# A change to a kernel

A Trainium2 kernel in raw Bass. Each change is traced through the code before it is run; then its result is given, and at the end why.

## The inputs

From the reference program:

~~~python
D_MODEL = 1024
BATCH = 1
SEQ = 512
DEPTH = 1
CHUNK = 64
CONV_DIM = D_MODEL // 2
CONV_WIDTH = 31
N_HEADS = 8
HEAD_DIM = 64
ATT_DIM = N_HEADS * HEAD_DIM
QBLOCK = 128
D_FF = ((8 * D_MODEL + 3 * 256 - 1) // (3 * 256)) * 256
EPS = 1e-6
IN_COLS = 2 * CONV_DIM + 3 * ATT_DIM + 2 * D_MODEL
MOBA_HEADS = D_MODEL // 128
MOBA_WIDTH = MOBA_HEADS * HEAD_DIM
DIFF_HEADS = D_MODEL // 256
DIFF_QK_WIDTH = DIFF_HEADS * 2 * HEAD_DIM
DIFF_VDIM = 2 * HEAD_DIM
DIFF_WIDTH = DIFF_HEADS * DIFF_VDIM
MIX_WIDTH = MOBA_WIDTH + DIFF_WIDTH
IN_WIDTH = 4 * MOBA_WIDTH + 2 * DIFF_QK_WIDTH + 2 * DIFF_WIDTH
MOBA_BLOCK = 256
MOBA_TOPK = 3
MOBA_QCHUNK = 32
DIFF_QBLOCK = 128
NORM_EPS = 1e-6
NEG_INF = -1e30
_drawn_inputs = setup_inputs
def setup_inputs(seed=0):
    out = dict(first_inputs(seed))
    for name, value in second_inputs(seed + 1).items():
        if name != "x":
            out[name + "_2"] = value
    return out
def setup_inputs(seed=0):
    import zlib
    import numpy as np
    out = dict(_drawn_inputs(seed))
    spreads = {}
    factors = {'conv_ln_b': 4.366,
     'b_conv_branch': 2.746,
     'norm_g_2': 7.524,
     'moba_q_norm_2': 8.0,
     'moba_k_norm_2': 8.0,
     'diff_q_norm_2': 8.0,
     'diff_k_norm_2': 8.0,
     'lambda_q1_2': 8.0,
     'lambda_k1_2': 6.279,
     'lambda_q2_2': 5.84,
     'lambda_k2_2': 8.0,
     'diff_subln_2': 8.0}
    for name, (base, spread) in spreads.items():
        noise = np.random.default_rng([zlib.crc32(name.encode()), seed]).standard_normal(out[name].shape)
        drawn = base * np.exp(spread * noise) if base else spread * noise
        out[name] = __import__('jax').numpy.asarray(drawn.astype(out[name].dtype))
    for name, factor in factors.items():
        out[name] = (out[name] * factor).astype(out[name].dtype)
    return out
~~~

## The kernel

This version passes the check below. Parts that the changes do not touch are left out, as marked.

~~~python
from contextlib import ExitStack
import numpy as np
import concourse.bass as bass
from concourse import mybir
F32 = mybir.dt.float32
F32R = mybir.dt.float32r
BF16 = mybir.dt.bfloat16
ALU = mybir.AluOpType
ACT = mybir.ActivationFunctionType
AX = mybir.AxisListType
P = 128
T = 512
D = 1024
KC = D // P
TB = T // P
CONV = 512
CC = CONV // P
# ... lines 18 to 21 left out
EPS = 1.0e-6
# ... lines 23 to 31 left out
VEC = {}
# ... lines 33 to 39 left out
class Steps:
    def __init__(self, eng, sem):
        self.eng, self.sem, self.base, self.k, self.i, self.per = eng, sem, 0, 0, None, 0
    def do(self, instruction):
        instruction.then_inc(self.sem, 1)
        self.k += 1
        return instruction
    def wait(self, back=0):
        n = self.base + self.k - back
        self.eng.wait_ge(self.sem, n if self.i is None else self.i * self.per + n)
# ... lines 50 to 53 left out
    def leave(self, rounds):
        assert self.k == self.per, f"{self.sem}: {self.k} steps in a round, not {self.per}"
        self.base += self.per * (self.first + rounds)
        self.i, self.k = None, 0
def two_layer_block(nc, xT, vecs, wstream, outT):
    with ExitStack() as ctx:
        at = {}
        top = [-(-nc.sbuf_base // 128) * 128]
        def place(name, shape, dt, offset=None):
            size = int(np.prod(shape[1:])) * (2 if dt == BF16 else 4)
            if offset is None:
                offset = top[0]
                top[0] += -(-size // 128) * 128
            at[name] = offset
            return nc.alloc_sbuf_tensor_at(name, shape, dt, offset=offset)
        def sem(name):
            return ctx.enter_context(nc.semaphore(name))
        ones = place("ones", [P, P], F32)
        ident = place("ident", [P, P], F32)
        head_sel = place("head_sel", [P, 62], F32)
# ... lines 74 to 82 stand in the diff
        b_hi = place("b_hi", [P, KC, T], F32R)
        b_lo = place("b_lo", [P, KC, T], F32R)
        w_raw = place("w_raw", [P, 4, UNIT], F32)
        w_hi = place("w_hi", [P, 2, UNIT], F32R)
        w_lo = place("w_lo", [P, 2, UNIT], F32R)
        vec = place("vec", [P, NVEC], F32)
        ident_bf = place("ident_bf", [P, P], BF16)
        mask_bf = place("mask_bf", [P, P], BF16)
        tri = place("tri", [P, P], F32R)
        neg_ones = place("neg_ones", [P, P], F32R)
        scale_row = place("scale_row", [P, T], F32)
        lam_prod = place("lam_prod", [P, 2, 64], F32, at["vec"] + 4 * VEC["conv_w"])
        arena = top[0]
        limit = nc.sbuf_usable_end
        def arena_map(start=arena):
            pos = [start]
            def put(name, shape, dt):
                size = int(np.prod(shape[1:])) * (2 if dt == BF16 else 4)
                t = place(name, shape, dt, pos[0])
# ... lines 102 to 105 left out
        g_lo8 = place("g_lo8", [P, KC, T], F32, at["resid"])
# ... lines 107 to 151 left out
        put = arena_map(at["a_hi"])
# ... lines 153 to 156 left out
        r_exp3 = put("r_exp3", [P, TB, P], F32)
        put = arena_map()
        y_qk = put("y_qk", [P, 16, T], F32)
        v2_tok = put("v2_tok", [P, TB, 2 * CONV], F32)
        dist = put("dist", [P, T], F32)
        second = arena_map(at["dist"] + 4 * T)
        bias_h = place("bias_h", [P, T], F32, at["vec"] + 4 * VEC["lambdas"])
        assert at["bias_h"] + 4 * T <= at["scale_row"]
        att2 = second("att2", [P, 2, T], F32)
# ... lines 166 to 168 left out
        k2_lo = second("k2_lo", [P, T], F32R)
        v2_hi = second("v2_hi", [P, TB, P + 64], F32R)
        v2_lo = second("v2_lo", [P, TB, P + 64], F32R)
        s2 = second("s2", [P, 2, 1280], F32)
# ... lines 173 to 180 stand in the diff
        sel_t = place("sel_t", [P, 16, P], F32R, at["b_lo"] + 4 * 16 * P)
        put = arena_map(at["att2"])
        sq_q = put("sq_q", [P, 16, T], F32)
        put = arena_map(at["pt_hi"])
# ... lines 185 to 188 left out
        out_sb = place("out_sb", [P, KC, T], F32, at["y_qk"])
        ps = ctx.enter_context(nc.psum_tensor("ps", [P, 8, 512], F32))
        psf = ps[:, :, :].rearrange("p b n -> p (b n)")
        gain_loaded, vec_loaded, x_again = sem("gain_loaded"), sem("vec_loaded"), sem("x_again")
        x_loaded = [sem(f"x_loaded{n}") for n in range(KC)]
        half_loaded, half_hi, half_lo = sem("half_loaded"), sem("half_hi"), sem("half_lo")
        raw_loaded = [sem(f"raw_loaded{n}") for n in range(4)]
        hi_ready, lo_ready, units_done = sem("hi_ready"), sem("lo_ready"), sem("units_done")
        consts = sem("consts")
        tile_drained, conv_tiles, m1_ready, att_tiles = sem("tile_drained"), sem("conv_tiles"), sem("m1_ready"), sem("att_tiles")
        split_hi, split_lo = sem("split_hi"), sem("split_lo")
        sq_ready, acc_ready, stat_ready, var_ready, std_ready = (
            sem("sq_ready"), sem("acc_ready"), sem("stat_ready"), sem("var_ready"), sem("std_ready"))
        rexp_ready, row_ready, row_copied = sem("rexp_ready"), sem("row_ready"), sem("row_copied")
        sig_ready = sem("sig_ready")
        vec_step, act_step, pool_step = sem("vec_step"), sem("act_step"), sem("pool_step")
        stage_hi, stage_lo, vstage_hi, vstage_lo = sem("stage_hi"), sem("stage_lo"), sem("vstage_hi"), sem("vstage_lo")
        z_ready, ln_ready, sp_ready = sem("z_ready"), sem("ln_ready"), sem("sp_ready")
        sph_ready, spl_ready, r_ready = sem("sph_ready"), sem("spl_ready"), sem("r_ready")
        pah_ready, pal_ready, lo_clamped = sem("pah_ready"), sem("pal_ready"), sem("lo_clamped")
        av_ready, att_hi_done, att_drained = sem("av_ready"), sem("att_hi_done"), sem("att_drained")
        taps_done, mean_ready, conv_y, ln_var, ln_root = (
            sem("taps_done"), sem("mean_ready"), sem("conv_y"), sem("ln_var"), sem("ln_root"))
        conv_clamped, conv_sig, conv_act = sem("conv_clamped"), sem("conv_sig"), sem("conv_act")
        x_new, sel_ready, dist_ready = sem("x_new"), sem("sel_ready"), sem("dist_ready")
        ssq_ready, rows_var, rows_std, rows_ready = sem("ssq_ready"), sem("rows_var"), sem("rows_std"), sem("rows_ready")
# ... lines 215 to 222 stand in the diff
        out_read, raw_copied, dsq_ready, dss_ready, dvar_ready, drs_ready, d_final, att2_final, mixed_ready = (
            sem("out_read"), sem("raw_copied"), sem("dsq_ready"), sem("dss_ready"), sem("dvar_ready"),
            sem("drs_ready"), sem("d_final"), sem("att2_final"), sem("mixed_ready"))
        pool_held, gap_zeroed = sem("pool_held"), sem("gap_zeroed")
        stored = sem("stored")
        block = ctx.enter_context(nc.Block())
        def col(name, j=0, n=1):
            if isinstance(j, int):
                return vec[:, VEC[name] + j:VEC[name] + j + n]
            return vec[:, bass.ds(j + VEC[name], n)]
        def chunk(buf, j):
            if isinstance(j, int):
                return buf[:, j, :]
            return buf[:, bass.ds(j, 1), :].rearrange("p a n -> p (a n)")
        HEADS = 8
        Z_COL = (0, 512, 1024, 896)
# ... lines 239 to 247 left out
        LN_SQ = (q_raw[:, 0, :], k_raw[:, 0, :], q_raw[:, 1, :], k_raw[:, 1, :])
        ln_v, ln_t, ln_y = q_raw[:, 0, :], q_raw[:, 1, :], k_raw[:, 0, :]
        CONV_E = (q_raw[:, 0, :], q_raw[:, 1, :], k_raw[:, 1, :], k_raw[:, 0, :])
        S_COL = (896, 1024, 512, 0)
        P_COL = (0, 512, 1024, 896)
        CONSTS = 14
        OUT_BANK, PT_BANK, S_BANK, GATE_BANK = 0, 1, 4, 7
        W2_BANKS = (7, 5, 0, 1, 2, 3, 4, 6)
        def is_diff(c):
            return c % 2 == 0
        def chunk_of(c):
            return (4 if is_diff(c) else 0) + c // 2
        def tq_of(c, head=0):
# ... lines 261 to 271 stand in the diff
            def load_x(c):
                sp_eng.dma_start(resid[:, c, :], xT[:, c, :]).then_inc(x_loaded[c], 16)
            sp_eng.dma_start(vec[:, 0:KC], vecs[:, 0:KC]).then_inc(gain_loaded, 16)
            load_x(0)
# ... lines 276 to 301 left out
        def _(pe):
            def products(out, s_hi, s_lo, m_hi, m_lo, first=False, last=False):
                pe.matmul(out, s_hi, m_hi, start=first, stop=False, skip_group_check=True)
                pe.matmul(out, s_hi, m_lo, start=False, stop=False, skip_group_check=True)
                return pe.matmul(out, s_lo, m_hi, start=False, stop=last, skip_group_check=True)
            def unit_tile(n, slot, bank, m_hi, m_lo, chunks=KC, at_chunk=0, first=True, last=True, fresh=None, late=None, middle=None):
                pe.wait_ge(lo_ready, n + 1)
                for c in range(chunks):
# ... lines 310 to 316 left out
                    mm = products(ps[:, bank, :], w_hi[:, slot, w], w_lo[:, slot, w],
# ... lines 318 to 325 left out
            def total(acc, n):
                pe.wait_ge(acc_ready, n)
                for b in range(TB):
                    mm = pe.matmul(ps[:, 6, b:b + 1], acc[:, 0, b * P:(b + 1) * P], ones[:, 0:1],
# ... lines 330 to 334 left out
            def first_four(u0, t0, m_hi, m_lo, x_hi, x_lo, fresh):
# ... lines 336 to 338 left out
                def piece(k, c):
                    mm = products(ps[:, FIRST_BANKS[k], :], *weights(k, c), m_hi[:, c, :], m_lo[:, c, :],
# ... lines 341 to 353 left out
            def spread(r_exp, q):
                pe.wait_ge(rexp_ready, q + 1)
                for b in range(TB):
                    mm = pe.matmul(ps[:, 7, b * P:(b + 1) * P], r_exp[:, b, :], ident[:, :], start=True, stop=True)
                mm.then_inc(row_ready, 1)
            def token_tiles(u0):
                for u in range(4):
                    pe.wait_ge(lo_ready, u0 + u + 1)
                    for kk in range(2):
                        c = 2 * u + kk
                        for b in range(TB):
                            tok = slice(b * P, (b + 1) * P)
                            w = slice(kk * 512, (kk + 1) * 512)
                            mm = products(ps[:, b, :], a_hi[:, c, tok], a_lo[:, c, tok],
# ... lines 368 to 370 left out
            for c in range(KC):
# ... lines 372 to 375 left out
                mm = products(ps[:, 0, :], w_hi[:, 0, w], w_lo[:, 0, w], a_hi[:, c, :], a_lo[:, c, :],
# ... lines 377 to 386 left out
            def scores(h):
                c, rows = h // 2, slice(64 * (h % 2), 64 * (h % 2) + 64)
# ... lines 389 to 395 left out
                for o in Z_COL:
                    mm = pe.matmul(z[:, o:o + P], ident_bf[:, :], mask_bf[:, :], start=False, stop=False, skip_group_check=True)
                mm.then_inc(z_ready, 1)
            def suffix_sums(h):
# ... lines 400 to 405 left out
                for j in range(TB):
                    for j2 in range(j + 1, TB):
                        o = Z_COL[j] + (j2 - j) * P
                        width = (TB - j2) * P
                        for parts in (sp_hi, sp_lo):
                            mm = pe.matmul(z[:, o:o + width], neg_ones[:, :], parts[:, Z_COL[j2]:Z_COL[j2] + width],
                                           start=False, stop=False, skip_group_check=True)
                mm.then_inc(r_ready, 1)
            def weighted_values(h):
# ... lines 415 to 424 left out
                for j in range(TB):
                    w = slice(Z_COL[j], Z_COL[j] + (TB - j) * P)
                    mm = products(ps[:, 7, j * P:T], v_hi[:, j, :], v_lo[:, j, :], pa_hi[:, w], pa_lo[:, w], first=j == 0)
# ... lines 428 to 437 left out
            def half_tile(n, side, bank, m_hi, m_lo, at_chunk, chunks=range(CC)):
                for c in chunks:
                    w = slice((side * CC + c) * P, (side * CC + c + 1) * P)
                    mm = products(ps[:, bank, :], w_hi[:, n % 2, w], w_lo[:, n % 2, w], m_hi[:, at_chunk + c, :], m_lo[:, at_chunk + c, :],
# ... lines 442 to 451 left out
            def conv_mean():
                pe.wait_ge(taps_done, 1)
                pe.wait_ge(tile_drained, CREDIT + T_G + 6)
                for c in range(CC):
                    mm = pe.matmul(ps[:, 0, :], ones[:, :], conv_acc[:, c, :], start=c == 0, stop=c == CC - 1)
                mm.then_inc(mean_ready, 1)
            def conv_square_sum():
                pe.wait_ge(att_drained, 1)
                for c in range(CC):
                    pe.wait_ge(sq_ready, KC + c + 1)
                    mm = pe.matmul(ps[:, 7, :], ones[:, :], LN_SQ[c], start=c == 0, stop=c == CC - 1)
# ... lines 463 to 547 left out
            for j in range(16):
                pe.wait_ge(sq_ready, 5 * KC + CC + j + 1)
                mm = pe.matmul(ps[0:32, 4, :], head_sel[:, 30 - 2 * j:62 - 2 * j], sq_q[:, j, :],
                               start=j == 0, stop=j == 15)
            mm.then_inc(ssq_ready, 1)
            def value_piece(u0, n, rows=False):
# ... lines 554 to 556 left out
                w = slice(kk * 512, (kk + 1) * 512)
                for b in range(TB):
                    tok = slice(b * P, (b + 1) * P)
                    mm = products(ps[:, b, :], a_hi[:, n, tok], a_lo[:, n, tok], w_hi[:, u % 2, w], w_lo[:, u % 2, w],
                                  first=n == 0, last=n == KC - 1)
                    if kk and b == TB - 1:
                        mm.then_inc(units_done, 1)
                    if rows:
                        norm_row(4 * n + b)
            def norm_row(n):
                if n >= 2:
                    pe.wait_ge(nb_used, n - 1)
                j, bank = NORM_ORDER[n], 6 + n % 2
# ... lines 570 to 576 stand in the diff
                if hd:
                    pe.wait_ge(s2_biased, 4 * hd)
                for b in (3, 2, 0, 1):
                    o = S_BANK * 512 + S_COL[b]
                    width = (b + 1) * P
                    tok = slice(b * P, (b + 1) * P)
                    mm = products(psf[:, o:o + width], q2_hi[rows, tok], q2_lo[rows, tok],
                                  k2_hi[rows, 0:width], k2_lo[rows, 0:width], first=b != 0)
# ... lines 585 to 591 stand in the diff
                    for b in range(j, TB):
                        src = S_COL[b] + j * P
                        o = PT_BANK * 512 + P_COL[j] + (b - j) * P
                        mm = pe.transpose(psf[:, o:o + P], s2[:, head, src:src + P], ident[:, :])
# ... lines 596 to 615 stand in the diff
                    pe.wait_ge(lo_ready, U_G2 + c + 1)
                for k in range(4 * half, 4 * half + 4):
                    w = slice(k * P, (k + 1) * P)
                    mm = products(ps[:, GATE_BANK, :], w_hi[:, c % 2, w], w_lo[:, c % 2, w], a_hi[:, k, :], a_lo[:, k, :],
                                  first=k == 0)
                if half:
# ... lines 622 to 628 stand in the diff
                    j = W2_ORDER[n]
                    w = slice(j * P, (j + 1) * P)
                    mm = products(ps[:, W2_BANKS[t], :], w_hi[:, t % 2, w], w_lo[:, t % 2, w], b_hi[:, j, :], b_lo[:, j, :],
                                  first=n == 0, last=n == KC - 1)
                if last == KC:
                    mm.then_inc(units_done, 1)
# ... lines 635 to 641 left out
            for n in range(KC):
                value_piece(U_V2 + 4, n, rows=n < 4)
# ... lines 644 to 651 left out
            for c in range(0, KC, 2):
                more = c + 2 < KC
# ... lines 654 to 657 left out
                if more:
# ... lines 659 to 661 left out
                if more:
# ... lines 663 to 665 left out
                if not more:
# ... lines 667 to 670 left out
                if more:
                    gate_half(c + 2, 0)
                    scores2(c + 3, 0)
                else:
# ... lines 675 to 686 stand in the diff
        @block.scalar
        def _(act):
            A = Steps(act, act_step)
            def split_weights(n4, k, width=UNIT):
# ... lines 691 to 693 left out
                act.activation(w_hi[:, k % 2, 0:width], w_raw[:, k, 0:width], ACT.Copy).then_inc(hi_ready, 1)
            def ahead(n4, k, width=UNIT):
                split_weights(n4 if k < 2 else n4 + 1, (k + 2) % 4, width)
            def std(q):
                act.wait_ge(var_ready, q + 1)
                act.activation(ncol[:, 0, :], ps[:, 6, TB:2 * TB], ACT.Sqrt).then_inc(std_ready, 1)
            def split_first(u, k, hi):
                act.wait_ge(raw_loaded[k], (u // 4 + 1) * 16)
                act.activation(hi, w_raw[:, k, :], ACT.Copy).then_inc(hi_ready, 1)
            def split_next(u, k):
                act.wait_ge(raw_loaded[k], (u // 4 + 2) * 16)
                act.wait_ge(units_done, u + k + 1)
                act.activation(w_hi[:, k, :], w_raw[:, k, :], ACT.Copy).then_inc(hi_ready, 1)
            def row(q, dst):
                act.wait_ge(row_ready, q + 1)
                act.activation(dst[:, :], ps[:, 7, :], ACT.Copy).then_inc(row_copied, 1)
# ... lines 710 to 774 left out
            def head_out(h):
                rows = slice(64 * (h % 2), 64 * (h % 2) + 64)
# ... lines 777 to 931 left out
            def square_q(j, k):
                act.wait_ge(tile_drained, j + (CREDIT + T_Q2 + 1))
                act.activation(chunk(sq_q, j), chunk(y_qk, j), ACT.Square).then_inc(sq_ready, 1)
# ... lines 935 to 948 left out
            def stage_qk2(c):
                act.wait_ge(nb_used, 2 * c + 2)
                if c:
                    act.wait_ge(s2_ready, 2 * c)
                j = chunk_of(c)
                act.activation(q2_hi[:, :], y_qk[:, j, :], ACT.Copy).then_inc(qk2_hi, 1)
# ... lines 955 to 971 stand in the diff
                act.wait_ge(pt_ready, tq + 1)
                if tq:
                    act.wait_ge(av2_ready, tq)
                act.activation(pt_hi[:, :], psf[:, PT_BANK * 512:PT_BANK * 512 + 1280], ACT.Copy).then_inc(pth_ready, 1)
            def gate_sigmoid(c):
                e = gate_e[:, chunk_of(c), :]
                act.wait_ge(gate_clamped, c + 1)
                A.do(act.activation(e, e, ACT.Exp, scale=-1.0))
                A.wait()
                A.do(act.activation(e, e, ACT.Ln, bias=1.0))
                A.wait()
                act.activation(e, e, ACT.Exp, scale=-1.0).then_inc(gate_sig, 1)
            def square_out(c):
                act.wait_ge(raw_copied, c // 2 + 1)
# ... lines 986 to 999 stand in the diff
            split_unit(U_V2 + 2)
            act.wait_ge(rows_ready, 1)
            act.wait_ge(rows_zeroed, 2)
            act.activation(rows_hi[0:32, :], ps[0:32, 5, :], ACT.Copy).then_inc(rows_hi_ready, 1)
            act.preload_act_table_set("natural_log_exp_and_others")
            for n in (3, 4, 5):
                split_unit(U_V2 + n)
            stage_v2(0)
            stage_qk2(0)
            split_unit(U_V2 + 6)
            split_unit(U_V2 + 7)
            split_unit(U_G2)
            exponentials(0, 0)
            exponentials(0, 1)
            stage_qk2(1)
            for c in range(0, KC, 2):
                more = c + 2 < KC
# ... lines 1017 to 1019 left out
                if c:
                    exponentials(c, 1)
                    gate_sigmoid(c - 1)
                    stage_v2(c)
# ... lines 1024 to 1026 left out
                if more:
# ... lines 1028 to 1030 left out
                stage_v2(c + 1)
# ... lines 1032 to 1035 left out
                if more:
# ... lines 1037 to 1048 left out
        def _(dve):
            V = Steps(dve, vec_step)
            def ts(out, in0, s1, op0, s2_=None, op1=None):
                if op1 is None:
                    return dve.tensor_scalar(out, in0, s1, None, op0)
                return dve.tensor_scalar(out, in0, s1, s2_, op0, op1)
            def tt(out, in0, in1, op):
                return dve.tensor_tensor(out, in0, in1, op)
# ... lines 1057 to 1089 left out
            def add_square(sq, n_sq, c):
                dve.wait_ge(sq_ready, n_sq + c + 1)
                V.wait()
                add = V.do if c < KC - 1 else (lambda x: x.then_inc(acc_ready, 1))
# ... lines 1094 to 1112 left out
            def some_taps(first, last):
                for n in range(first, last):
                    c, k = n // TAPS, n % TAPS
                    src, w = u_pad[:, c, k:k + T], col("conv_w", n)
# ... lines 1117 to 1130 left out
            def glu_drain(n):
                dst = glu_b if n % 2 else glu_a
# ... lines 1133 to 1136 left out
            def qk_drain(n):
                dst = k_raw if n % 2 else q_raw
                drain(dst[:, n // 2, :], None, U_QK + n, QK_BANKS[n % 2])
            def gate_drain(g):
                dst = g_lo8[:, g, :] if g < KC else g_hi8[:, g - KC, :]
# ... lines 1142 to 1159 left out
            def head_low(h):
                rows = slice(64 * (h % 2), 64 * (h % 2) + 64)
# ... lines 1162 to 1296 left out
            def new_residual(q, src, sq, n_sq, gain_post, gain_next, dst_hi, dst_lo, n_hi, r_exp):
# ... lines 1298 to 1303 left out
                for c in range(KC):
                    V.do(tt(src[:, c, :], src[:, c, :], ps[:, 7, :], ALU.mult))
                    V.wait()
                    dve.scalar_tensor_tensor(out=resid[:, c, :], in0=src[:, c, :], scalar=col(gain_post, c),
                                             in1=resid[:, c, :], op0=ALU.mult, op1=ALU.add).then_inc(x_new, 1)
# ... lines 1309 to 1318 left out
            def up_pairs(i, banks):
                for kk in range(2):
# ... lines 1321 to 1324 left out
                    dve.wait_ge(tile_drained, i * 4 + (CREDIT + T_UP + 2 * kk + 2))
                    tt(up_h[:, kk, :], up_u[:, kk, :], up_s[:, kk, :], ALU.mult).then_inc(x_new, 1)
                    dve.wait_ge(split_hi, i * 2 + (3 * KC + CC + kk + 1))
                    low(chunk(h_lo, j), up_h[:, kk, :], chunk(h_hi, j)).then_inc(split_lo, 1)
# ... lines 1329 to 1336 stand in the diff
            V.wait()
            V.do(ts(small[:, 4:5], small[:, 4:5], -LAMBDA_INIT, ALU.add))
            copy_tiles(ffo, sq_f, 3 * KC + CC)
            new_residual(3, ffo, sq_f2, 4 * KC + CC, "g_ffn_post", "g_2", a_hi, a_lo, 3 * KC + CC + FC, r_exp3)
            for k in range(4):
                drain(y_qk[:, k, :], None, U_Q2 + k, FIRST_BANKS[k])
            with dve.Fori(1, 4) as i:
                for k in range(4):
                    drain(chunk(y_qk, i * 4 + k), None, i * 4 + (U_Q2 + k), k)
            dve.wait_ge(ssq_ready, 1)
            rows_v, rows_u = ps[0:32, 5, :], ps[0:32, 4, :]
            ts(rows_v, rows_u, 1.0 / 64, ALU.mult, EPS, ALU.add).then_inc(rows_var, 1)
            dve.wait_ge(rows_std, 1)
            V.do(dve.reciprocal(rows_y[:, :], rows_t[:, :]))
            V.wait()
            V.do(tt(rows_u, rows_v, rows_y[:, :], ALU.mult))
            V.wait()
            V.do(dve.scalar_tensor_tensor(out=rows_u, in0=rows_u, scalar=-0.5, in1=rows_y[:, :], op0=ALU.mult, op1=ALU.mult))
            V.wait()
            dve.scalar_tensor_tensor(out=rows_v, in0=rows_u, scalar=1.5, in1=rows_y[:, :], op0=ALU.add, op1=ALU.mult
# ... lines 1357 to 1359 left out
            def drain_values(u0, at_col):
                dve.wait_ge(units_done, u0 + 4)
                for n in range(TB):
                    ts(v2_tok[:, n, at_col:at_col + CONV], ps[:, n, :], ncol[:, 2, n:n + 1], ALU.mult).then_inc(tile_drained, 1)
            drain_values(U_V2, CONV)
            gains = [small[:, 5:6]] * 4 + [small[:, 6:7]] * 4 + [col("moba_k")] * 4 + [col("diff_k")] * 4
            for n, j in enumerate(NORM_ORDER):
                dve.wait_ge(nb_ready, n + 1)
# ... lines 1368 to 1374 stand in the diff
            def biased(c, head):
                hd = 2 * c + head
                V.wait()
                dve.wait_ge(s2_ready, hd + 1)
                if c:
                    dve.wait_ge(pt_ready, tq_of(c - 1, head) + 1)
                V.do(dve.memset(small[:, 24:25], 0.0))
# ... lines 1382 to 1411 stand in the diff
            def gate2_drain(c):
# ... lines 1413 to 1486 stand in the diff
                tt(out_sb[:, t, :], ps[:, W2_BANKS[t], :], resid[:, t, :], ALU.add).then_inc(tile_drained, 1)
        @block.gpsimd
        def _(pool):
            def low_weights(n4, k, width=UNIT):
# ... lines 1491 to 1495 left out
            pool.memset(ones[:, :], 1.0).then_inc(consts, 1)
            pool.memset(ident[:, :], 0.0).then_inc(consts, 1)
# ... lines 1498 to 1503 left out
            for m in (ident, ident_bf):
                pool.affine_select(out=m[:, :], in_=m[:, :], compare_op=ALU.not_equal, fill=1.0, base=0,
                                   pattern=[[-1, P]], channel_multiplier=1).then_inc(consts, 1)
            pool.affine_select(out=mask_bf[:, :], in_=mask_bf[:, :], compare_op=ALU.is_gt, fill=NEG, base=0,
                               pattern=[[1, P]], channel_multiplier=-1).then_inc(consts, 1)
            pool.affine_select(out=tri_f[:, :], in_=tri_f[:, :], compare_op=ALU.is_ge, fill=0.0, base=0,
# ... lines 1510 to 1518 stand in the diff
            pool.memset(head_sel[0:64, 30:31], 1.0).then_inc(consts, 1)
            pool.wait_ge(consts, 13)
            pool.memset(head_sel[64:P, 31:32], 1.0).then_inc(consts, 1)
            pool.wait_ge(consts, 14)
# ... lines 1523 to 1538 left out
            def conv_clamp(c):
                pool.wait_ge(conv_y, CC + c + 1)
                pool.tensor_scalar(CONV_E[c], conv_acc[:, c, :], col("ln_b", c), -80.0, ALU.add, ALU.max).then_inc(conv_clamped, 1)
# ... lines 1542 to 1611 left out
            def hold():
                held.wait()
                held.do(pool.tensor_tensor(small[:, 28:29], small[:, 26:27], small[:, 27:28], ALU.add))
            def low_of(out, in0, high):
                return pool.tensor_tensor(out, in0, high.bitcast(F32), ALU.subtract)
            def stage_qk(c):
                j = chunk_of(c)
                for n, (dst, src, hi) in enumerate(((q2_lo, j, q2_hi), (k2_lo, KC + j, k2_hi))):
                    pool.wait_ge(qk2_hi, 2 * c + n + 1)
                    hold()
                    low_of(dst[:, :], y_qk[:, src, :], hi[:, :]).then_inc(qk2_lo, 1)
            def stage_v(c):
# ... lines 1624 to 1633 stand in the diff
                pool.tensor_scalar(gate_e[:, j, :], gate_g[:, j, :], -80.0, None, ALU.max).then_inc(gate_clamped, 1)
            def gate_silu(c):
                j = chunk_of(c)
                pool.wait_ge(gate_sig, c + 1)
                pool.tensor_tensor(gate_e[:, j, :], gate_g[:, j, :], gate_e[:, j, :], ALU.mult).then_inc(gate_act, 1)
            def gated_out(c):
                pool.wait_ge(gate_act, c + 1)
                pool.wait_ge(d_final, c // 2 + 1)
                pool.tensor_tensor(att2[:, 0, :], att2[:, 0, :], gate_e[:, chunk_of(c), :], ALU.mult).then_inc(att2_final, 1)
            def mixed_low(c):
                j = chunk_of(c)
                pool.wait_ge(split_hi, 4 * KC + CC + FC + c + 1)
# ... lines 1646 to 1651 stand in the diff
            stage_v(0)
            low_unit(U_V2 + 6)
            low_unit(U_V2 + 7)
# ... lines 1655 to 1658 left out
            for c in range(2, KC, 2):
                more = c + 2 < KC
# ... lines 1661 to 1673 left out
                if more:
# ... lines 1675 to 1720 left out
def kernel(**inputs):
# ... lines 1722 to 1724 left out
    def rows(x):
# ... lines 1726 to 1746 left out
~~~

## The check

Each version is built for the chip and then run in the instruction-level simulator with its race detector on. The run must end, and the outputs must be finite and agree with the reference within bounds. A version can fail by a data race, a semaphore race, a deadlock, NaN or inf, wrong values, a read of memory that it has not written, or a refusal by the build. The simulator fills memory that was never written with NaN and refuses most reads of bytes that still belong to an earlier tile. The race detector takes semaphore waits and drains, with what follows from them, as order. Queue order serves between TensorE's matmuls and transposes, except in the row-tile case below; on another engine it does not order a compute instruction's write after an earlier compute instruction's read, whatever the distance. It also counts as data races, when nothing orders them, two engines on one PSUM bank and 32-partition quadrant, reads included; two matmuls from different row tiles of one tiling mode into one bank and quadrant; and two Pool instructions in which different Q7 cores both read or both write the same 16 partitions, the cores being counted from each operand's start partition. A wait on an engine's compute instruction covers its earlier compute instructions. Most reads of SBUF or PSUM bytes last written under another tensor's name are refused, padding included.

## Change 1, to the kernel above

~~~diff
--- before.py
+++ after.py
@@ -74,9 +74,9 @@
         ncol = place("ncol", [P, 4, 4], F32)
         small = place("small", [P, 32], F32)
         smax = place("smax", [P, 2, 4], F32)
-        neg_max = place("neg_max", [P, 2, 4], F32)
-        den = place("den", [P, 2, 4], F32)
-        rden = place("rden", [P, 2, 4], F32)
+        fac = place("fac", [P, 4], F32)
+        den = place("den", [P, 2, 2, 4], F32)
+        rden = place("rden", [P, 4], F32)
         resid = place("resid", [P, KC, T], F32)
         a_hi = place("a_hi", [P, KC, T], F32R)
         a_lo = place("a_lo", [P, KC, T], F32R)
@@ -173,8 +173,11 @@
         pt_hi = second("pt_hi", [P, 1280], F32R)
         pt_lo = second("pt_lo", [P, 1280], F32R)
         d_sq = place("d_sq", [P, T], F32, at["y_qk"] + 4 * T * 4)
-        d_v = place("d_v", [P, T], F32, at["y_qk"] + 4 * T * 12)
         d_y = place("d_y", [P, T], F32, at["y_qk"])
+        vd_hi = place("vd_hi", [P, TB, P], F32R, at["y_qk"] + 4 * T * 12)
+        vd_lo = place("vd_lo", [P, TB, 2 * CONV], F32R, at["v2_tok"])
+        rx_d = place("rx_d", [P, TB, P], F32, at["y_qk"] + 4 * T * 8)
+        rx_m = place("rx_m", [P, TB, P], F32, at["y_qk"] + 4 * T * 5)
         gate_g = place("gate_g", [P, KC, T], F32, at["b_lo"])
         gate_e = place("gate_e", [P, KC, T], F32, at["b_hi"])
         sel_f = place("sel_f", [P, 16, P], F32, at["b_lo"])
@@ -215,8 +218,9 @@
         rows_zeroed, rows_hi_ready, rows_split = sem("rows_zeroed"), sem("rows_hi_ready"), sem("rows_split")
         nb_ready, nb_used = sem("nb_ready"), sem("nb_used")
         lam_sum, lam_exp = sem("lam_sum"), sem("lam_exp")
-        s2_ready, s2_biased, max_ready, p2_exp, p2_norm = (
-            sem("s2_ready"), sem("s2_biased"), sem("max_ready"), sem("p2_exp"), sem("p2_norm"))
+        s2_ready, s2_biased, p2_exp, p2_joined = (
+            sem("s2_ready"), sem("s2_biased"), sem("p2_exp"), sem("p2_joined"))
+        rx_ready, row2_ready, row2_used = sem("rx_ready"), sem("row2_ready"), sem("row2_used")
         qk2_hi, qk2_lo, v2_hi_ready, v2_lo_ready = sem("qk2_hi"), sem("qk2_lo"), sem("v2_hi_ready"), sem("v2_lo_ready")
         pt_ready, pth_ready, ptl_ready, av2_ready = sem("pt_ready"), sem("pth_ready"), sem("ptl_ready"), sem("av2_ready")
         gate_clamped, gate_sig, gate_act = sem("gate_clamped"), sem("gate_sig"), sem("gate_act")
@@ -261,11 +265,18 @@
             return 3 * (c // 2) + (0 if is_diff(c) else 1 + head)
         W2_ORDER = tuple(chunk_of(c) for c in range(KC))
         NORM_ORDER = tuple(j for c in range(KC) for j in (chunk_of(c), KC + chunk_of(c)))
-        def value_parts(c, buf, src):
-            if is_diff(c):
-                return buf[:, :, 0:P], src
-            return (buf[:, :, :].rearrange("p b (h f) -> p b h f", f=64)[:, :, 0:3:2, :],
-                    src.rearrange("p b (h f) -> p b h f", f=64))
+        def half_of(c, head):
+            return head if is_diff(c) else 1 - head
+        def kind_of(c):
+            return 0 if is_diff(c) else 1
+        def chunk_values(c, buf):
+            j = chunk_of(c)
+            return buf[:, :, j * P:(j + 1) * P]
+        def by_heads(buf):
+            return buf.rearrange("p b (h f) -> p b h f", f=64)
+        spare = ps[:, 3:7:3, 256:512]
+        def halves(x):
+            return x.rearrange("p (h n) -> p h n", h=2)
         FIRST_BANKS = (4, 5, 2, 3)
         @block.sync
         def _(sp_eng):
@@ -570,7 +581,8 @@
                 pe.matmul(ps[:, bank, :], sel_t[:, j, :], rows_hi[:, :], start=True, stop=False)
                 pe.matmul(ps[:, bank, :], sel_t[:, j, :], rows_lo[:, :], start=False, stop=True).then_inc(nb_ready, 1)
             def scores2(c, head):
-                rows = slice(64 * head, 64 * head + 64)
+                at_row = 64 * half_of(c, head)
+                rows = slice(at_row, at_row + 64)
                 hd = 2 * c + head
                 if head == 0:
                     pe.wait_ge(qk2_lo, 2 * c + 2)
@@ -585,7 +597,10 @@
                 mm.then_inc(s2_ready, 1)
             def transposes(c, head=0):
                 tq = tq_of(c, head)
-                pe.wait_ge(p2_norm, tq + 1)
+                if is_diff(c):
+                    pe.wait_ge(p2_joined, c // 2 + 1)
+                else:
+                    pe.wait_ge(p2_exp, 2 * c + head + 1)
                 if tq:
                     pe.wait_ge(ptl_ready, tq)
                 for j in range(TB):
@@ -596,20 +611,31 @@
                 mm.then_inc(pt_ready, 1)
             def values2(c, head=0):
                 tq = tq_of(c, head)
-                cols = slice(64 * head, 64 * head + P)
+                at_col = 64 * half_of(c, head)
+                if is_diff(c):
+                    v_hi2, v_lo2 = vd_hi, chunk_values(c, vd_lo)
+                else:
+                    v_hi2, v_lo2 = v2_hi[:, :, at_col:at_col + P], v2_lo[:, :, at_col:at_col + P]
                 if head == 0:
                     pe.wait_ge(v2_lo_ready, c + 1)
                     if not is_diff(c):
-                        pe.wait_ge(gap_zeroed, c // 2 + 1)
-                    if c:
-                        pe.wait_ge(out_read, c)
+                        pe.wait_ge(gap_zeroed, 2)
+                        pe.wait_ge(raw_copied, c // 2 + 1)
+                    elif c:
+                        pe.wait_ge(out_read, c // 2)
                 pe.wait_ge(ptl_ready, tq + 1)
                 for j in range(TB):
                     width = (TB - j) * P
                     w = slice(P_COL[j], P_COL[j] + width)
-                    mm = products(ps[:, OUT_BANK, j * P:T], v2_hi[:, j, cols], v2_lo[:, j, cols],
+                    mm = products(ps[:, OUT_BANK, j * P:T], v_hi2[:, j, :], v_lo2[:, j, :],
                                   pt_hi[:, w], pt_lo[:, w], first=j == 0 and head == 0)
                 mm.then_inc(av2_ready, 1)
+            def den_rows(c):
+                pe.wait_ge(rx_ready, c + 1)
+                pe.wait_ge(d_final, c // 2 + 1)
+                for b in range(TB):
+                    mm = pe.transpose(spare[:, b // 2, b % 2 * P:(b % 2 + 1) * P], rx_m[:, b, :], ident[:, :])
+                mm.then_inc(row2_ready, 1)
             def gate_half(c, half):
                 if half == 0:
                     pe.wait_ge(tile_drained, CREDIT + T_G2 + c)
@@ -622,7 +648,16 @@
                     mm.then_inc(units_done, 1)
             def square_sum(c):
                 pe.wait_ge(dsq_ready, c // 2 + 1)
-                pe.matmul(ps[:, OUT_BANK, :], ones[:, :], d_sq[:, :], start=True, stop=True).then_inc(dss_ready, 1)
+                pe.wait_ge(rx_ready, c + 1)
+                if c:
+                    pe.wait_ge(row2_used, c // 2)
+                for n in range(2):
+                    pe.matmul(spare[:, n, :], ones[:, :], d_sq[:, n * 256:(n + 1) * 256], start=True, stop=False,
+                              skip_group_check=True)
+                    for b in range(2):
+                        mm = pe.matmul(spare[:, n, b * P:(b + 1) * P], rx_d[:, 2 * n + b, :], ident[:, :], start=False,
+                                       stop=b == 1, skip_group_check=True)
+                mm.then_inc(dss_ready, 1)
             def out_chunks(t, first, last):
                 for n in range(first, last):
                     pe.wait_ge(mixed_ready, n + 1)
@@ -675,12 +710,13 @@
                     pe.wait_ge(s2_biased, 4 * 16)
                     pe.wait_ge(lo_ready, U_W2 + 2)
                     out_chunks(1, 0, KC - 2)
+                den_rows(c + 1)
                 values2(c + 1, 1)
                 if more:
                     transposes(c + 2)
             out_chunks(0, KC - 2, KC)
             out_chunks(1, KC - 2, KC)
-            pe.wait_ge(out_read, KC)
+            pe.wait_ge(out_read, KC // 2)
             for t in range(2, KC):
                 pe.wait_ge(lo_ready, U_W2 + t + 1)
                 out_chunks(t, 0, KC)
@@ -955,17 +991,21 @@
                 act.activation(k2_hi[:, :], y_qk[:, KC + j, :], ACT.Copy).then_inc(qk2_hi, 1)
             def stage_v2(c):
                 act.wait_ge(tile_drained, CREDIT + T_V2 + (4 if is_diff(c) else 8))
-                if c:
-                    act.wait_ge(av2_ready, tq_of(c))
-                j = chunk_of(c)
-                dst, src = value_parts(c, v2_hi, v2_tok[:, :, j * P:(j + 1) * P])
-                act.activation(dst, src, ACT.Copy).then_inc(v2_hi_ready, 1)
+                if c == 0:
+                    act.wait_ge(qk2_lo, 2)
+                if c > 1:
+                    act.wait_ge(av2_ready, tq_of(c - 2, 1) + 1 if not is_diff(c) else tq_of(c - 2) + 1)
+                src = chunk_values(c, v2_tok)
+                if is_diff(c):
+                    act.activation(vd_hi[:, :, :], src, ACT.Copy).then_inc(v2_hi_ready, 1)
+                else:
+                    act.activation(by_heads(v2_hi[:, :, :])[:, :, 0:3:2, :], by_heads(src), ACT.Copy).then_inc(v2_hi_ready, 1)
             def exponentials(c, head):
-                act.wait_ge(max_ready, 2 * c + head + 1)
-                for b in (3, 2, 0, 1):
+                for n, b in enumerate((3, 2, 0, 1)):
+                    act.wait_ge(s2_biased, 4 * (2 * c + head) + n + 1)
                     w = slice(S_COL[b], S_COL[b] + (b + 1) * P)
-                    e = act.activation(s2[:, head, w], s2[:, head, w], ACT.Exp,
-                                       bias=neg_max[:, head, b:b + 1], accum_out=den[:, head, b:b + 1])
+                    e = act.activation(s2[:, head, w], s2[:, head, w], ACT.Exp, scale=-1.0,
+                                       bias=smax[:, head, b:b + 1], accum_out=den[:, kind_of(c), half_of(c, head), b:b + 1])
                 e.then_inc(p2_exp, 1)
             def high_probs(c, head=0):
                 tq = tq_of(c, head)
@@ -986,14 +1026,14 @@
                 act.activation(d_sq[:, :], att2[:, 0, :], ACT.Square).then_inc(dsq_ready, 1)
             def first_root(c):
                 act.wait_ge(dvar_ready, c // 2 + 1)
-                A.do(act.activation(d_y[:, :], d_v[:, :], ACT.Ln))
+                A.do(act.activation(halves(d_y[:, :]), spare, ACT.Ln))
                 A.wait()
                 act.activation(d_y[:, :], d_y[:, :], ACT.Exp, scale=-0.5).then_inc(drs_ready, 1)
             def high_mixed(c):
                 if is_diff(c):
                     act.wait_ge(att2_final, c // 2 + 1)
                 else:
-                    act.wait_ge(out_read, c + 1)
+                    act.wait_ge(out_read, c // 2 + 1)
                 act.activation(b_hi[:, chunk_of(c), :], att2[:, c % 2, :], ACT.Copy).then_inc(split_hi, 1)
             act.wait_ge(rows_var, 1)
             act.activation(rows_t[:, :], ps[0:32, 5, :], ACT.Sqrt).then_inc(rows_std, 1)
@@ -1329,8 +1369,8 @@
             up_pairs(0, FIRST_BANKS)
             with dve.Fori(1, FC // 2) as i:
                 up_pairs(i, range(4))
-            ts(small[:, 5:6], col("moba_q"), 0.125, ALU.mult)
-            ts(small[:, 6:7], col("diff_q"), 0.125, ALU.mult)
+            ts(small[:, 5:6], col("moba_q"), -0.125, ALU.mult)
+            ts(small[:, 6:7], col("diff_q"), -0.125, ALU.mult)
             ts(small[:, 7:8], col("subln"), 1.0 - LAMBDA_INIT, ALU.mult)
             dve.wait_ge(lam_exp, 1)
             V.do(tt(small[:, 4:5], small[:, 3:4], small[:, 2:3], ALU.subtract))
@@ -1368,7 +1408,7 @@
                 dve.scalar_tensor_tensor(out=y_qk[:, j, :], in0=ps[:, 6 + n % 2, :], scalar=gains[j], in1=y_qk[:, j, :],
                                          op0=ALU.mult, op1=ALU.mult).then_inc(nb_used, 1)
             def slopes(c, head=0):
-                n = 16 + c // 2 if is_diff(c) else 8 + 2 * (c // 2) + head
+                n = 9 + c if is_diff(c) else 7 + c
                 if 2 * c + head:
                     dve.wait_ge(s2_biased, 4 * (2 * c + head))
                 V.do(ts(bias_h[:, :], dist[:, :], small[:, n:n + 1], ALU.mult))
@@ -1382,30 +1422,37 @@
                 for b in (3, 2, 0, 1):
                     w = slice(S_COL[b], S_COL[b] + (b + 1) * P)
                     dve.tensor_tensor_reduce(out=s2[:, head, w], in0=psf[:, S_BANK * 512 + w.start:S_BANK * 512 + w.stop],
-                                             in1=bias_h[:, (3 - b) * P:T], scale=1.0, scalar=-3.0e38,
-                                             op0=ALU.add, op1=ALU.max,
+                                             in1=bias_h[:, (3 - b) * P:T], scale=1.0, scalar=3.0e38,
+                                             op0=ALU.add, op1=ALU.min,
                                              accum_out=smax[:, head, b:b + 1]).then_inc(s2_biased, 1)
-                dve.wait_ge(s2_biased, 4 * (hd + 1))
-                ts(neg_max[:, head, :], smax[:, head, :], -1.0, ALU.mult).then_inc(max_ready, 1)
-            def normalised(c, head):
-                dve.wait_ge(p2_exp, 2 * c + head + 1)
-                V.do(dve.reciprocal(rden[:, head, :], den[:, head, :]))
-                V.wait()
-                if is_diff(c) and head:
-                    V.do(ts(rden[:, 1, :], rden[:, 1, :], small[:, 4:5], ALU.mult))
-                    V.wait()
+            def joined(c):
+                dve.wait_ge(p2_exp, 2 * c + 2)
+                V.do(dve.reciprocal(rden[:, :], den[:, 0, 1, :]))
+                V.wait()
+                V.do(dve.scalar_tensor_tensor(out=fac[:, :], in0=rden[:, :], scalar=small[:, 4:5], in1=den[:, 0, 0, :],
+                                              op0=ALU.mult, op1=ALU.mult))
+                V.wait()
                 for b in (3, 2, 0, 1):
                     w = slice(S_COL[b], S_COL[b] + (b + 1) * P)
-                    r = rden[:, head, b:b + 1]
-                    if not is_diff(c):
-                        x = ts(s2[:, head, w], s2[:, head, w], r, ALU.mult)
-                    elif head == 0:
-                        V.do(ts(s2[:, 0, w], s2[:, 0, w], r, ALU.mult))
-                    else:
-                        x = dve.scalar_tensor_tensor(out=s2[:, 0, w], in0=s2[:, 1, w], scalar=r, in1=s2[:, 0, w],
-                                                     op0=ALU.mult, op1=ALU.add)
-                if not is_diff(c) or head:
-                    x.then_inc(p2_norm, 1)
+                    x = dve.scalar_tensor_tensor(out=s2[:, 0, w], in0=s2[:, 1, w], scalar=fac[:, b:b + 1], in1=s2[:, 0, w],
+                                                 op0=ALU.mult, op1=ALU.add)
+                x.then_inc(p2_joined, 1)
+            def den_small(c):
+                dve.wait_ge(p2_exp, 2 * c + 2)
+                if is_diff(c):
+                    V.do(dve.scalar_tensor_tensor(out=den[:, 0, 0, :], in0=den[:, 0, 0, :], scalar=P * EPS, in1=den[:, 0, 0, :],
+                                                  op0=ALU.mult, op1=ALU.mult))
+                else:
+                    V.do(dve.reciprocal(den[:, 1, :, :], den[:, 1, :, :]))
+            def den_spread(c):
+                V.wait()
+                dve.wait_ge(qk2_lo, 4 if is_diff(c) else 6)
+                if is_diff(c):
+                    r = den[:, 0, 0, :].rearrange("p (b o) -> p b o", o=1).to_broadcast([P, TB, P])
+                    dve.tensor_copy(rx_d[:, :, :], r).then_inc(rx_ready, 1)
+                else:
+                    r = den[:, 1, :, :].rearrange("p h (b o) -> p b h o", o=1).to_broadcast([P, TB, 2, 64])
+                    dve.tensor_copy(by_heads(rx_m[:, :, :]), r).then_inc(rx_ready, 1)
             def low_probs(c, head=0):
                 dve.wait_ge(pth_ready, tq_of(c, head) + 1)
                 low(pt_lo[:, :], psf[:, PT_BANK * 512:PT_BANK * 512 + 1280], pt_hi[:, :]).then_inc(ptl_ready, 1)
@@ -1413,74 +1460,75 @@
                 dve.wait_ge(units_done, U_G2 + c + 1)
                 tt(gate_g[:, chunk_of(c), :], ps[:, GATE_BANK, :], scale_row[:, :], ALU.mult).then_inc(tile_drained, 1)
             def gated(c):
-                dve.wait_ge(gate_act, c + 1)
+                dve.wait_ge(row2_used, c // 2 + 1)
                 dve.wait_ge(av2_ready, tq_of(c, 1) + 1)
                 if c > 1:
                     dve.wait_ge(mixed_ready, c - 1)
                 tt(att2[:, 1, :], ps[:, OUT_BANK, :], gate_e[:, chunk_of(c), :], ALU.mult).then_inc(out_read, 1)
+            def gate_row(c):
+                g = halves(gate_e[:, chunk_of(c), :])
+                dve.wait_ge(gate_act, c + 1)
+                dve.wait_ge(row2_ready, c // 2 + 1)
+                tt(g, spare, g, ALU.mult).then_inc(row2_used, 1)
             def raw_out(c):
                 dve.wait_ge(av2_ready, tq_of(c) + 1)
                 if c:
                     dve.wait_ge(mixed_ready, c - 1)
                 dve.tensor_copy(att2[:, 0, :], ps[:, OUT_BANK, :]).then_inc(raw_copied, 1)
-                V.do(dve.memset(v2_hi[:, :, 64:P].bitcast(F32), 0.0))
-                dve.memset(v2_lo[:, :, 64:P].bitcast(F32), 0.0).then_inc(gap_zeroed, 1)
             def variance(c):
                 dve.wait_ge(dss_ready, c // 2 + 1)
-                ts(d_v[:, :], ps[:, OUT_BANK, :], 1.0 / P, ALU.mult, EPS, ALU.add).then_inc(dvar_ready, 1)
-                dve.wait_ge(dvar_ready, c // 2 + 1)
-                dve.memset(small[:, 25:26], 0.0).then_inc(out_read, 1)
+                ts(spare, spare, 1.0 / P, ALU.mult).then_inc(dvar_ready, 1)
             def root(c):
                 dve.wait_ge(drs_ready, c // 2 + 1)
                 V.do(tt(d_sq[:, :], d_y[:, :], d_y[:, :], ALU.mult))
                 V.wait()
-                V.do(dve.scalar_tensor_tensor(out=d_sq[:, :], in0=d_sq[:, :], scalar=-0.5, in1=d_v[:, :],
+                V.do(dve.scalar_tensor_tensor(out=spare, in0=halves(d_sq[:, :]), scalar=-0.5, in1=spare,
                                               op0=ALU.mult, op1=ALU.mult))
                 V.wait()
-                V.do(dve.scalar_tensor_tensor(out=d_y[:, :], in0=d_sq[:, :], scalar=1.5, in1=d_y[:, :],
+                V.do(dve.scalar_tensor_tensor(out=spare, in0=spare, scalar=1.5, in1=halves(d_y[:, :]),
                                               op0=ALU.add, op1=ALU.mult))
                 V.wait()
-                dve.scalar_tensor_tensor(out=att2[:, 0, :], in0=att2[:, 0, :], scalar=small[:, 7:8], in1=d_y[:, :],
+                a = halves(att2[:, 0, :])
+                dve.scalar_tensor_tensor(out=a, in0=a, scalar=small[:, 7:8], in1=spare,
                                          op0=ALU.mult, op1=ALU.mult).then_inc(d_final, 1)
             dve.wait_ge(dist_ready, 2)
             slopes(0)
             biased(0, 0)
             biased(0, 1)
             drain_values(U_V2 + 4, 0)
-            normalised(0, 0)
-            normalised(0, 1)
-            slopes(1, 0)
+            joined(0)
+            den_small(0)
             biased(1, 0)
+            den_spread(0)
             low_probs(0)
             for c in range(0, KC, 2):
                 more = c + 2 < KC
                 slopes(c + 1, 1)
-                normalised(c + 1, 0)
                 biased(c + 1, 1)
                 if more:
                     slopes(c + 2)
                 gate2_drain(c)
                 raw_out(c)
+                low_probs(c + 1, 0)
                 if more:
                     biased(c + 2, 0)
-                normalised(c + 1, 1)
-                low_probs(c + 1, 0)
-                if more:
-                    normalised(c + 2, 0)
+                den_small(c + 1)
+                den_spread(c + 1)
                 variance(c)
                 gate2_drain(c + 1)
                 if more:
                     biased(c + 2, 1)
-                    root(c)
+                root(c)
                 low_probs(c + 1, 1)
                 if more:
-                    normalised(c + 2, 1)
-                    slopes(c + 3, 0)
+                    joined(c + 2)
+                    den_small(c + 2)
+                gate_row(c + 1)
+                if more:
                     biased(c + 3, 0)
-                else:
-                    root(c)
                 gated(c + 1)
                 if more:
+                    den_spread(c + 2)
                     low_probs(c + 2)
             for t in range(KC):
                 dve.wait_ge(units_done, U_W2 + t + 1)
@@ -1510,9 +1558,7 @@
                                pattern=[[-1, P]], channel_multiplier=1).then_inc(consts, 1)
             pool.memset(u_pad[:, :, 0:TAPS - 1], 0.0)
             for h in range(8):
-                pool.memset(small[:, 8 + h:9 + h], 2.0 ** -(h + 1))
-            for h in range(4):
-                pool.memset(small[:, 16 + h:17 + h], 2.0 ** (-2 * (h + 1)))
+                pool.memset(small[:, 8 + h:9 + h], -2.0 ** -(h + 1))
             pool.wait_ge(consts, 11)
             pool.tensor_copy(tri[:, :], tri_f[:, :]).then_inc(consts, 1)
             pool.wait_ge(consts, 12)
@@ -1624,10 +1670,12 @@
                 j = chunk_of(c)
                 pool.wait_ge(v2_hi_ready, c + 1)
                 hold()
-                src = v2_tok[:, :, j * P:(j + 1) * P]
-                dst, src_ = value_parts(c, v2_lo, src)
-                high, _ = value_parts(c, v2_hi, src)
-                low_of(dst, src_, high).then_inc(v2_lo_ready, 1)
+                src = chunk_values(c, v2_tok)
+                if is_diff(c):
+                    low_of(chunk_values(c, vd_lo), src, vd_hi[:, :, :]).then_inc(v2_lo_ready, 1)
+                else:
+                    low_of(by_heads(v2_lo[:, :, :])[:, :, 0:3:2, :], by_heads(src),
+                           by_heads(v2_hi[:, :, :])[:, :, 0:3:2, :]).then_inc(v2_lo_ready, 1)
             def gate_clamp(c):
                 j = chunk_of(c)
                 pool.wait_ge(tile_drained, CREDIT + T_G2 + c + 1)
@@ -1646,6 +1694,9 @@
                 hold()
                 low_of(b_lo[:, j, :], att2[:, c % 2, :], b_hi[:, j, :]).then_inc(mixed_ready, 1)
             held.do(pool.memset(small[:, 26:28], 0.0))
+            pool.wait_ge(ssq_ready, 1)
+            pool.memset(v2_hi[:, :, 64:P].bitcast(F32), 0.0).then_inc(gap_zeroed, 1)
+            pool.memset(v2_lo[:, :, 64:P].bitcast(F32), 0.0).then_inc(gap_zeroed, 1)
             for n in range(2, 6):
                 low_unit(U_V2 + n)
             stage_qk(0)
~~~

### Trace

**Step 1. The hunks.**
- Placement: `neg_max` goes; `fac` [P,4], `den` [P,2,2,4] and `rden` [P,4] are each still one 128-byte slot. `d_v` goes. `vd_hi` takes y_qk chunk 12, `rx_d` chunk 8, `rx_m` chunk 5, and `vd_lo` overlays `v2_tok`.
- Semaphores: `max_ready` and `p2_norm` go; `p2_joined`, `rx_ready`, `row2_ready`, `row2_used` come.
- Helpers: `half_of`, `kind_of`, `chunk_values`, and `spare = ps[:, 3:7:3, 256:512]`, the upper halves of banks 3 and 6.
- PE: new waits in `transposes` and `values2`; new `den_rows`; `square_sum` moves from bank 0 to `spare`; `out_read` counts halve.
- ACT: `stage_v2`, `exponentials` (scale -1, bias `smax`), `first_root` reads `spare`.
- DVE: negated gains, min for max, `joined`, `den_small`, `den_spread`, `gate_row`, new loop order.
- Pool: negative slopes, one-off gap memsets, `vd_lo` written.

**Step 2. Slopes.** Are the removed calls `slopes(1, 0)` and `slopes(c + 3, 0)` missed? Small column 8+h holds -2^-(h+1). `slopes(0)` uses column 9, exponent 2, the first diff head's old 2^-2. `biased(1, 0)` is now half 1 of chunk 0, whose old column was 8+0+1 = 9: the same slope. `slopes(1, 1)` uses 7+1 = 8, for half 0. Middle: c=4 uses 13 and half 1 of c=5 needs 8+4+1 = 13. Last: c=6 uses 15, c=7 head 0 needs 15, head 1 uses 14. These agree.

**Step 3. Signs and normalisation.** The scores and the bias are both negated, the reduction is min, and exp(-x + min) equals the old exp(s - max). `fac` = small4·den0/den1, so the joined weights are den0 times the true ones. `square_sum` adds P·EPS·den0² through `rx_d` and `ident`, and `variance` divides by P, so the scale cancels in the root. For moba, `den_rows` transposes 1/den into feature rows and `gate_row` multiplies the gate. Both layouts put token block b at bank b//2, column b%2·128, matching `halves`. The values hold up.

**Step 4. Overlaid bytes.** `vd_hi` sits on the k chunk for c=0 (8+4 = 12); `stage_v2(0)` has `act.wait_ge(qk2_lo, 2)`, after both low parts of c=0. `rx_d` sits on k of c=1 and waits `qk2_lo` 4. `rx_m` sits on q of c=2 (chunk 5) and waits 6. `vd_lo` is written under its own name over just the columns later read, and the later moba drain writes columns 0 to 511, while the diff chunks use 512 to 1023. Each new name is written before it is read.

**Step 5. Value gap.** The pool zeroes columns 64:128 of `v2_hi` and `v2_lo` once. Staging writes column blocks 0 and 2 only, so the zeros survive. Half 1 reads 64:192, half 0 reads 0:128. `pe.wait_ge(gap_zeroed, 2)` orders the first read.

**Step 6. Bank 0.** `values2(1, 0)` waits `raw_copied` 1, and `values2(2)` waits `out_read` 1, which `gated(1)` raises after its read. Bank 0 is covered now that the square sum has left it.

**Step 7. Who else uses banks 3 and 6?** `PT_BANK` is 1 and `P_COL[2]` is 1024, so the transposes for j=2 write from flat column 512+1024 = 1536: bank 3, columns 0 to 255, all 128 partitions. `S_BANK` is 4 and `S_COL[1]` is 1024, so scores for b=1 write bank 6. Disjoint columns do not help: the Trainium skill's PSUM page says two engines in one bank and quadrant collide whatever the addresses. So every use of `spare` by DVE or ACT must be ordered against `transposes` and `scores2`, and DVE's uses against `high_probs` too.

**Step 8. `gate_row` against scores.** At c=0, `gate_row(1)` reads banks 3 and 6. `scores2(3, 0)` precedes `den_rows(1)` on PE, and `row2_ready` covers it. `scores2(3, 1)` waits `s2_biased` 28, raised by `biased(3, 0)`, which follows `gate_row(1)` on DVE. Bank 6 is ordered here.

**Step 9. `gate_row` against transposes.** Is bank 3 ordered likewise? PE issues, in printed contiguous lines, `den_rows(c + 1)`, `values2(c + 1, 1)`, `transposes(c + 2)`. At c=0:
- `values2(1, 1)`: tq = 2, waits `ptl_ready` 3, raised by `low_probs(1, 1)`.
- `transposes(2)`: waits `p2_joined` 2, raised by `joined(2)`, and `ptl_ready` 3.

DVE issues `low_probs(c + 1, 1)`, `joined(c + 2)`, `den_small(c + 2)`, `gate_row(c + 1)`. Both waits are met by instructions ahead of `gate_row(1)`. Its own completion, `row2_used`, is awaited on PE only in `square_sum`, the next one with `pe.wait_ge(row2_used, c // 2)`, beyond `transposes(2)`. So PE may write bank 3 while DVE reads it in `tt(g, spare, g, ALU.mult)`.

Could the opposite order hold, with transposes before `gate_row`? `gate_row` waits `row2_ready` 1, from before the transposes, and `gate_act` 2. On ACT, `gate_sigmoid(1)` comes right after `exponentials(2, 1)`. `high_probs(2)` needs `joined(2)`, hence that exponential, so it lies after `gate_sigmoid(1)`. The pool's order around `gate_silu` is left out, but no printed wait ties `gate_act` to `pt_ready`. The pair stays unordered, and it recurs at c=2 and c=4.

**Step 10. `root` against scores.** `scores2(3, 0)` writes bank 6 after `s2_biased` 24, raised by `biased(2, 1)`, which precedes `root(0)` on DVE. `root(0)` writes `spare` in bank 6. The remaining wait, `qk2_lo` 8, comes through the pool; whether `stage_qk(3)` stands after `gated_out(0)`, which waits `d_final`, is in left-out lines. This is open.

**Step 11. `variance` and `first_root` in bank 3.** Their order against `transposes(1, 1)` and `high_probs(1, 1)` depends on left-out loop lines. This too is open.

**Step 12. Deadlock.** `gate_row(1)` needs `gate_act` 2, from `exponentials(2, 1)`, which needs `biased(2, 1)`, earlier on DVE. `den_rows(1)` needs `rx_ready` 2 and `d_final` 1, both issued earlier. No cycle shows.

**Step 13. Weighing.** Values, overlays and counts hold. The fault is in shared banks: `gate_row(c + 1)` on DVE and `transposes(c + 2)` on PE meet in bank 3 with no wait between them, first at c=0. Step 10 may add another. The forecast is a data race by PSUM bank conflict; the remaining doubt lies in the unseen pool order.

Verdict before the run: it fails with a data race (chance of passing: 14 in 100).

### Result

The version deadlocked.

~~~text
DeadlockException: Deadlock detected!
simulate(): machine quiescent with 41 timeline(s) still parked — deadlock:
  core 0 I-3351: parked on SemWait { wait: SyncWait { sync_type: semaphore, id: 119, ant_name: Some("lo_ready"), wait_mode: sem_ge_imm, wait_value: Some(143), wait_reg: None }, receive_overhead_ns: 29 }
  core 0 I-5486: parked on SemWait { wait: SyncWait { sync_type: semaphore, id: 186, ant_name: Some("qk2_lo"), wait_mode: sem_ge_imm, wait_value: Some(2), wait_reg: None }, receive_overhead_ns: 8 }
~~~

## Trying a fix

The message parks one queue on `qk2_lo` 2 and another on `lo_ready` 143. The change put `act.wait_ge(qk2_lo, 2)` into `stage_v2(0)`, which the scalar engine issues before `stage_qk2(0)`. Only `stage_qk2(0)` raises `qk2_hi` to 2, and the pool's `stage_qk(0)` waits for that before it raises `qk2_lo`. The scalar engine thus waits for its own later work. The pool stays in `stage_qk(0)`, never reaches `low_unit(U_V2 + 6)`, and `lo_ready` likely stops at 142. The wait guards chunk 12 under `vd_hi`, so it must stay; `stage_qk2(0)` has to be issued first. Step 4 passed over this order. The bank 3 conflict of step 9 is mended too: `transposes(c + 2)` has to wait for `row2_used`.

~~~diff
--- before.py
+++ after.py
@@ -600,4 +600,6 @@
                 if is_diff(c):
                     pe.wait_ge(p2_joined, c // 2 + 1)
+                    if c:
+                        pe.wait_ge(row2_used, c // 2)
                 else:
                     pe.wait_ge(p2_exp, 2 * c + head + 1)
@@ -1045,6 +1047,6 @@
             for n in (3, 4, 5):
                 split_unit(U_V2 + n)
+            stage_qk2(0)
             stage_v2(0)
-            stage_qk2(0)
             split_unit(U_V2 + 6)
             split_unit(U_V2 + 7)
~~~

After the swap `qk2_hi` reaches 2 on `nb_used` 2, which needs no staged value, so the pool and the scalar engine go on. The `row2_used` wait counts one per earlier pair of chunks, and `den_rows` stands before it on the tensor engine. A cycle through the unseen pool order around `gate_silu` is unlikely. The larger risk is another conflict in banks 3 and 6, between `variance`, `first_root` or `root` and scores or transposes, which the deadlock hid. Chance of passing: 48 in 100.

The patched version failed with a data race.

~~~text
PsumBankConflict: PSUM bank conflict (core 0): PE WRITE(ps) and the earlier Activation READ(ps) both use PSUM bank 3, partitions 0-31, and nothing orders them: the earlier instruction is Activation instruction #444 and engine PE is only synchronized with Activation instructions through #443. Two engines may not access one 2048-byte PSUM bank within the same 32-partition quadrant at the same time, reads included and whether or not their bytes overlap (here partitions 0-127 on Activation and 0-127 on PE): the bank is one single-ported RAM per partition and the hardware does not arbitrate. On trn2 the NEFF runs to completion and NRT reports TRAINIUM_NC_ERROR_TYPE_PSUM_COLLISION (NRT_EXEC_COMPLETED_WITH_ERR, code 1004), a colliding read can return corrupted data and a colliding Activation or DVE write is mostly dropped; measured for every pairing of a PE write, an Activation read or write and a DVE read or write in one block, clean across quadrants and across banks. Order the two with a semaphore wait, or put them on different banks. (neuron-cc's scheduler fences such pairs, in a pass co
~~~

### A second try, on top of the first

The deadlock is gone, and a second fault that it hid now shows: an Activation read and a PE write in bank 3, ordered only up to Activation #443, not #444. The message is cut at its end. Activation reads bank 3 in `high_probs` and, since the change moved the square sum to `spare`, in `first_root`. Three pairs lack a printed wait: `square_sum` after `high_probs(c + 1)`, `transposes(c + 1, 1)` after `first_root`, and `den_rows` after `high_probs(c + 1, 1)`. Which is #444 rests on left-out lines. Returning the square sum to bank 0 and its variance to `d_v` removes the first two with steps 10 and 11; chunk 13 is free after `qk2_lo` 6. `values2` then waits for `dvar_ready`, and `den_rows` for `ptl_ready`, as `values2(c + 1, 1)` does next.

~~~diff
--- before.py
+++ after.py
@@ -174,4 +174,5 @@
         pt_lo = second("pt_lo", [P, 1280], F32R)
         d_sq = place("d_sq", [P, T], F32, at["y_qk"] + 4 * T * 4)
+        d_v = place("d_v", [P, T], F32, at["y_qk"] + 4 * T * 13)
         d_y = place("d_y", [P, T], F32, at["y_qk"])
         vd_hi = place("vd_hi", [P, TB, P], F32R, at["y_qk"] + 4 * T * 12)
@@ -623,5 +624,5 @@
                     if not is_diff(c):
                         pe.wait_ge(gap_zeroed, 2)
-                        pe.wait_ge(raw_copied, c // 2 + 1)
+                        pe.wait_ge(dvar_ready, c // 2 + 1)
                     elif c:
                         pe.wait_ge(out_read, c // 2)
@@ -636,4 +637,5 @@
                 pe.wait_ge(rx_ready, c + 1)
                 pe.wait_ge(d_final, c // 2 + 1)
+                pe.wait_ge(ptl_ready, tq_of(c, 1) + 1)
                 for b in range(TB):
                     mm = pe.transpose(spare[:, b // 2, b % 2 * P:(b % 2 + 1) * P], rx_m[:, b, :], ident[:, :])
@@ -652,12 +654,8 @@
                 pe.wait_ge(dsq_ready, c // 2 + 1)
                 pe.wait_ge(rx_ready, c + 1)
-                if c:
-                    pe.wait_ge(row2_used, c // 2)
-                for n in range(2):
-                    pe.matmul(spare[:, n, :], ones[:, :], d_sq[:, n * 256:(n + 1) * 256], start=True, stop=False,
-                              skip_group_check=True)
-                    for b in range(2):
-                        mm = pe.matmul(spare[:, n, b * P:(b + 1) * P], rx_d[:, 2 * n + b, :], ident[:, :], start=False,
-                                       stop=b == 1, skip_group_check=True)
+                pe.matmul(ps[:, OUT_BANK, :], ones[:, :], d_sq[:, :], start=True, stop=False, skip_group_check=True)
+                for b in range(TB):
+                    mm = pe.matmul(ps[:, OUT_BANK, b * P:(b + 1) * P], rx_d[:, b, :], ident[:, :], start=False,
+                                   stop=b == TB - 1, skip_group_check=True)
                 mm.then_inc(dss_ready, 1)
             def out_chunks(t, first, last):
@@ -1029,5 +1027,5 @@
             def first_root(c):
                 act.wait_ge(dvar_ready, c // 2 + 1)
-                A.do(act.activation(halves(d_y[:, :]), spare, ACT.Ln))
+                A.do(act.activation(d_y[:, :], d_v[:, :], ACT.Ln))
                 A.wait()
                 act.activation(d_y[:, :], d_y[:, :], ACT.Exp, scale=-0.5).then_inc(drs_ready, 1)
@@ -1480,17 +1478,16 @@
             def variance(c):
                 dve.wait_ge(dss_ready, c // 2 + 1)
-                ts(spare, spare, 1.0 / P, ALU.mult).then_inc(dvar_ready, 1)
+                ts(d_v[:, :], ps[:, OUT_BANK, :], 1.0 / P, ALU.mult).then_inc(dvar_ready, 1)
             def root(c):
                 dve.wait_ge(drs_ready, c // 2 + 1)
                 V.do(tt(d_sq[:, :], d_y[:, :], d_y[:, :], ALU.mult))
                 V.wait()
-                V.do(dve.scalar_tensor_tensor(out=spare, in0=halves(d_sq[:, :]), scalar=-0.5, in1=spare,
+                V.do(dve.scalar_tensor_tensor(out=d_sq[:, :], in0=d_sq[:, :], scalar=-0.5, in1=d_v[:, :],
                                               op0=ALU.mult, op1=ALU.mult))
                 V.wait()
-                V.do(dve.scalar_tensor_tensor(out=spare, in0=spare, scalar=1.5, in1=halves(d_y[:, :]),
+                V.do(dve.scalar_tensor_tensor(out=d_y[:, :], in0=d_sq[:, :], scalar=1.5, in1=d_y[:, :],
                                               op0=ALU.add, op1=ALU.mult))
                 V.wait()
-                a = halves(att2[:, 0, :])
-                dve.scalar_tensor_tensor(out=a, in0=a, scalar=small[:, 7:8], in1=spare,
+                dve.scalar_tensor_tensor(out=att2[:, 0, :], in0=att2[:, 0, :], scalar=small[:, 7:8], in1=d_y[:, :],
                                          op0=ALU.mult, op1=ALU.mult).then_inc(d_final, 1)
             dve.wait_ge(dist_ready, 2)
~~~

Banks 3 and 6 now have one visitor, `den_rows` with `gate_row`, and waits stand on both sides of it. Bank 0 is handed from `raw_out` to the square sum and, after `variance`, to `values2`, in the order that the kernel before the change already used, so no cycle is expected. The new risks are the reuse of chunk 13, which `den_spread(c + 1)` orders ahead of `variance`, and some further hazard in left-out lines. They weigh less than the repair. Chance of passing: 77 in 100.

The patched version passed the check.

The run confirms that the patched version ends without deadlock, race or wrong values; it was not run on a chip. It cures both faults, but gives up the square sum's move out of bank 0, so `values2(c + 1, 0)` waits for `variance` again. Which of the three pairs raised the second message was a guess at left-out lines, and whether each of the three was really unordered rests on those lines too. No run tested the `row2_used`, `ptl_ready` and bank 0 edits apart.

## Why change 1 failed

A wait cannot be met by an instruction behind it on its own queue; this follows from the code, and the Trainium skill's PSUM page calls the ScalarE queue strict FIFO. Before the change `stage_v2(0)` stood in the same place without such a wait. A chip would hang too (not run). The second rule is step 7's, between engines in either direction: before the change no square sum or row transpose entered bank 3, and bank 0 passed on by `out_read`.

The trace in hindsight. Step 4 went wrong. It closed `act.wait_ge(qk2_lo, 2)` as "after both low parts of c=0", assuming that the producer can run while ScalarE waits.

Step 12 wrote "No cycle shows" after following only `gate_row(1)` and `den_rows(1)`; the new ScalarE wait was not followed back. Step 13 carried this on with "overlays and counts hold" and placed its remaining doubt in the unseen pool order, while the hang stands in printed lines.

Step 7's bank arithmetic and step 9's counts recount correctly, and no printed wait of the failing version orders `gate_row(c + 1)` before `transposes(c + 2)`. No run showed that race: the first run hung, and from the first try on `transposes` waits for `row2_used`. A certain hang should have ranked first.

Step 7 listed the uses of `spare` by DVE or ACT only. PE writes it too, in `square_sum` and `den_rows`, while ScalarE reads bank 3 in `high_probs`. The second run reported a PE write against an Activation read, which such a pair gives, but so does step 11's open pair of `first_root` and `transposes`. The doubts of steps 10 and 11 fall away in the patched version, where `variance`, `first_root` and `root` no longer touch banks 3 and 6.

To carry over. When a change adds a semaphore wait, find the first place that issues it and follow the semaphore through every engine back to its source; if a link that the count needs is issued later on the waiting engine's own queue, the kernel hangs. When it borrows part of a PSUM bank, list every engine's reads and writes of that bank, TensorE's new writes included, and see that waits order any two engines that share a 32-partition quadrant of it.
